# A change to a kernel

A Trainium2 kernel in raw Bass. Each change is traced through the code before it is run; then its result is given, and at the end why.

## The inputs

From the reference program:

~~~python
D_MODEL = 1024
BATCH = 1
SEQ = 512
DEPTH = 2
HEAD_DIM = 64
BLOCK = 128
EPS = 1e-6
FOX_HEADS = 4
MLA_HEADS = 4
MLA_Q_RANK = 256
MLA_KV_RANK = 128
MLA_NOPE_DIM = 64
MLA_ROPE_DIM = 32
MLA_V_DIM = 64
ROPE_THETA = 10000.0
SWA_HEADS = 4
SWA_KV_HEADS = 2
WINDOW = 128
DSA_HEADS = 4
DSA_IDX_HEADS = 8
DSA_IDX_DIM = 32
DSA_TOPK_MAX = 256
N_ALIBI = SWA_HEADS + DSA_HEADS
N_EXPERTS = 16
N_GROUPS = 4
EXPERTS_PER_GROUP = N_EXPERTS // N_GROUPS
TOP_K_EXPERTS = 2
D_EXPERT = 256
IN_SIZES = (
    FOX_HEADS * HEAD_DIM, FOX_HEADS * HEAD_DIM, FOX_HEADS * HEAD_DIM, FOX_HEADS,
    MLA_Q_RANK, MLA_KV_RANK, MLA_ROPE_DIM,
    SWA_HEADS * HEAD_DIM, SWA_KV_HEADS * HEAD_DIM, SWA_KV_HEADS * HEAD_DIM,
    DSA_HEADS * HEAD_DIM, HEAD_DIM, HEAD_DIM,
    DSA_IDX_HEADS * DSA_IDX_DIM, DSA_IDX_DIM, DSA_IDX_HEADS,
)
N_IN = sum(IN_SIZES)
D_MIX = FOX_HEADS * HEAD_DIM + MLA_HEADS * MLA_V_DIM + SWA_HEADS * HEAD_DIM + DSA_HEADS * HEAD_DIM
def setup_inputs(seed: int = 0) -> dict:
    key = jax.random.key(seed)
    ks = jax.random.split(key, 24)
    f32 = jnp.float32
    nrm = lambda k, shape, s: jax.random.normal(k, shape, f32) * s
    D = D_MODEL
    return {
        'x': nrm(ks[0], (BATCH, SEQ, D), 1.0),
        'c': nrm(ks[1], (BATCH, D), 1.0),
        'w_ada': nrm(ks[2], (DEPTH, D, 6 * D), 0.5 * D ** -0.5),
        'b_ada': nrm(ks[3], (DEPTH, 6 * D), 0.02),
        'g_norm1': 1.0 + nrm(ks[4], (DEPTH, D), 0.02),
        'w_in': nrm(ks[5], (DEPTH, D, N_IN), D ** -0.5),
        'b_forget': 1.0 + nrm(ks[6], (DEPTH, FOX_HEADS), 0.1),
        'g_q_mla': 1.0 + nrm(ks[7], (DEPTH, MLA_Q_RANK), 0.02),
        'w_q_up': nrm(ks[8], (DEPTH, MLA_Q_RANK, MLA_HEADS * (MLA_NOPE_DIM + MLA_ROPE_DIM)), MLA_Q_RANK ** -0.5),
        'g_kv_mla': 1.0 + nrm(ks[9], (DEPTH, MLA_KV_RANK), 0.02),
        'w_kv_up': nrm(ks[10], (DEPTH, MLA_KV_RANK, MLA_HEADS * (MLA_NOPE_DIM + MLA_V_DIM)), MLA_KV_RANK ** -0.5),
        'sinks': nrm(ks[11], (DEPTH, SWA_HEADS), 0.5),
        'w_out': nrm(ks[12], (DEPTH, D_MIX, D), D_MIX ** -0.5),
        'g_norm2': 1.0 + nrm(ks[13], (DEPTH, D), 0.02),
        'w_router': nrm(ks[14], (D, N_EXPERTS), D ** -0.5),
        'b_router': nrm(ks[15], (N_EXPERTS,), 0.01),
        'w_gate': nrm(ks[16], (DEPTH, N_EXPERTS, D, D_EXPERT), D ** -0.5),
        'w_up': nrm(ks[17], (DEPTH, N_EXPERTS, D, D_EXPERT), D ** -0.5),
        'w_down': nrm(ks[18], (DEPTH, N_EXPERTS, D_EXPERT, D), D_EXPERT ** -0.5),
        'g_final': 1.0 + nrm(ks[19], (D,), 0.02),
    }
def setup_inputs(seed=0):
    import zlib
    import numpy as np
    out = dict(_drawn_inputs(seed))
    spreads = {}
    factors = {'g_norm1': 2.819,
     'b_forget': 3.225,
     'g_q_mla': 8.0,
     'g_kv_mla': 4.598,
     'g_final': 8.053,
     'sinks': 8.0}
    for name, (base, spread) in spreads.items():
        noise = np.random.default_rng([zlib.crc32(name.encode()), seed]).standard_normal(out[name].shape)
        drawn = base * np.exp(spread * noise) if base else spread * noise
        out[name] = __import__('jax').numpy.asarray(drawn.astype(out[name].dtype))
    for name, factor in factors.items():
        out[name] = (out[name] * factor).astype(out[name].dtype)
    return out
~~~

## The kernel

This version passes the check below. Parts that the changes do not touch are left out, as marked.

~~~python
import concourse.bass as bass
from concourse import mybir
import math
import numpy as np
F32 = mybir.dt.float32
I32 = mybir.dt.int32
ALU = mybir.AluOpType
ACT = mybir.ActivationFunctionType
AX = mybir.AxisListType
P = 128
SEQ, D, DEPTH = 512, 1024, 2
TT = SEQ // P
KT = D // P
HD = 64
# ... lines 15 to 18 left out
NOPE, ROPE = 64, 32
# ... lines 20 to 32 left out
ROUNDS = 3
# ... lines 34 to 36 left out
FORCED, FIRST = 4, 2
SLOTS_OF = 5
STEPS = [("L", 0, (3, 4)), ("L", 1, (0, 1)), ("H", 4, (2,)), ("H", 5, (3,)), ("H", 6, (4,)), ("L", 2, (0, 1)), ("H", 7, (2,)),
         ("H", 8, (3,)), ("L", 3, (4, 0)), ("H", 9, (1,)), ("H", 10, (2,))]
LOOP_TILE, LOOP_SLOT = 11, 3
STATIC = len(STEPS)
TILES = STATIC + 1
LOOP_AT = STATIC - 1
LAST = STATIC - 1
LAST_TILE = STEPS[LAST][1]
# ... lines 47 to 56 stand in the diff
    return list(zip([tile + 4] if kind == "H" else [2 * tile, 2 * tile + 1], slots))
USERS = {q: [(r, e) for r in range(STATIC) for e, at in experts_of(r) if at == q] for q in range(SLOTS_OF)}
USERS[LOOP_SLOT] = USERS[LOOP_SLOT] + [(STATIC, NE - 1)]
def landings(t):
    return 16 * ((t + 1) // 2)
def nth_use(r, q):
    return [n for n, _ in USERS[q]].index(r) + 1
GROUPS = "ABCD"
UNITS = [(g, i, h) for g in GROUPS for i in range(TT) for h in range(HEADS)]
QUADS = [(g, i) for g in GROUPS for i in range(TT)]
# ... lines 67 to 77 left out
def plan(l):
# ... lines 79 to 112 left out
    if l < DEPTH - 1:
# ... lines 114 to 141 left out
def trunk(nc, x_in, c_in, w_ada, b_ada, g_norm1, w_in, b_forget, g_q_mla, w_q_up, g_kv_mla, w_kv_up, sinks,
# ... lines 143 to 148 left out
    tok = sb("tok", TT, D)
# ... lines 150 to 175 left out
    bada = sb("bada", P)
# ... lines 177 to 186 left out
    rstd = small[:, 20:24]
# ... lines 188 to 203 left out
    iota, before, token1 = route[:, 0:P], route[:, P:2 * P], route[:, 2 * P:2 * P + 2 * TT]
# ... lines 205 to 220 left out
    latent = tok[:, :, :].rearrange("p i n -> p (i n)")
# ... lines 222 to 231 left out
    late = tok[:, :, :].rearrange("p i n -> p (i n)")
# ... lines 233 to 246 left out
    last_sel, gate_diag = tflat[:, 0:SEQ], tflat[:, SEQ:SEQ + len(ON_PE) * P]
    norm_diag = pflat[:, 0:SEQ]
    junk = tflat[:, D:D + 512]
    kept_gate, last_ids, last_slot = tiny[:, 96:104], tiny[:, 104:108], tiny[:, 108:110]
    freed = shared[:, 2 * D + 6144:2 * D + 2 * 6144].rearrange("p (a n) -> p a n", n=D)
    choice = [[tok[:, 0, :], tok[:, 1, :]]] + [[freed[:, 2 * i, :], freed[:, 2 * i + 1, :]] for i in range(TT - 1)]
    final_gain = wbuf[:, 0:D]
    first_sel = pflat[:, 0:SEQ].rearrange("p (i n) -> p i n", i=TT)
    forced_at = selmask[:, 704:704 + TT * FIRST].rearrange("p (i e) -> p i e", e=FIRST)
    xg, ysb = [tok[:, s, :] for s in range(2)], [tok[:, 2 + s, :] for s in range(2)]
    xgT = [hT[:, 2 * s:2 * s + 2, :].rearrange("p a n -> p (a n)") for s in range(2)]
    key, unsorted, order, place, base, wide, excess, jump = [selmask[:, 512 + 16 * n:528 + 16 * n] for n in range(8)]
    beyond = selmask[:, 640:704].rearrange("p (e n) -> p e n", n=4)
    hidt = pflat[:, D:D + 256]
    sg = [tflat[:, D + 256 * s:D + 256 * (s + 1)] for s in range(2)]
    hid = [tflat[:, D + 512 + 256 * s:D + 512 + 256 * (s + 1)] for s in range(2)]
    mod_rows = nc.dram_tensor("mod_rows", [3, D], F32, kind="Internal").ap()
    norm_rows2 = nc.dram_tensor("norm_rows2", [SEQ, D], F32, kind="Internal").ap()
    y_rows = nc.dram_tensor("y_rows", [MAX_TILES * P, D], F32, kind="Internal").ap()
    banks = [nc.alloc_psum_tensor(f"bank{n}", [P, 512], F32) for n in range(8)]
    sem = nc.alloc_semaphore
    consts_landed, consts_set = sem("consts_landed"), sem("consts_set")
# ... lines 269 to 275 stand in the diff
    first_squares, first_root = sem("first_squares"), sem("first_root")
    first_rows = sem("first_rows")
    fin_rows = sem("fin_rows")
    norm1_landed, scale1_ready = sem("norm1_landed"), sem("scale1_ready")
    small_landed, nsink_ready = sem("small_landed"), sem("nsink_ready")
    ada_landed, ada_used = [sem(f"ada_landed{n}") for n in range(ADA_SLOTS)], sem("ada_used")
    row_ready, sum_used = sem("row_ready"), sem("sum_used")
    win_landed = [sem(f"win_landed{n}") for n in range(len(CHUNKS))]
    rope_landed, wout_landed = sem("rope_landed"), sem("wout_landed")
    psum_filled, act_drained, dve_drained = sem("psum_filled"), sem("act_drained"), sem("dve_drained")
    dve_step, act_step = sem("dve_step"), sem("act_step")
    parts_filled, root_ready, xhat_ready = sem("parts_filled"), sem("root_ready"), sem("xhat_ready")
# ... lines 288 to 301 left out
    choice_landed = [sem(f"choice_landed{n}") for n in range(TT)]
    combined = sem("combined")
    both = range(2)
    gu_landed = [[sem(f"gu_landed{l}{n}") for n in range(SLOTS_OF)] for l in range(DEPTH)]
    d_landed = [[sem(f"d_landed{l}{n}") for n in range(SLOTS_OF)] for l in range(DEPTH)]
    hidt_filled, hidt_ready = [[sem(f"{n}{l}") for l in range(DEPTH)] for n in ("hidt_filled", "hidt_ready")]
    idx_ready, y_cleared = [sem(f"idx_ready{l}") for l in range(DEPTH)], sem("y_cleared")
    xg_landed = [[sem(f"xg_landed{l}{n}") for n in both] for l in range(DEPTH)]
    xt_filled, xt_act, xt_dve = [[sem(f"{n}{l}") for l in range(DEPTH)] for n in ("xt_filled", "xt_act", "xt_dve")]
    gu_filled, silu_ready, hidden_ready = [[sem(f"{n}{l}") for l in range(DEPTH)] for n in ("gu_filled", "silu_ready", "hidden_ready")]
    down_filled, y_taken = [[sem(f"{n}{l}") for l in range(DEPTH)] for n in ("down_filled", "y_taken")]
    y_stored = [[sem(f"y_stored{l}{n}") for n in both] for l in range(DEPTH)]
# ... lines 314 to 320 stand in the diff
    index = {(l, name): n for n, (l, name, _) in enumerate(jobs)}
    drainer = {(l, name): engine for l, name, engine in jobs}
    ordinal, count, count_of = {}, {"act": 0, "dve": 0}, []
    for l, name, engine in jobs:
        count[engine] += 1
        ordinal[l, name] = count[engine]
        count_of = count_of[0:l] + [dict(count)]
    RING = 6
    now = [0]
# ... lines 330 to 363 left out
        return eng.value_load(turns_i[0:1, 0:1], min_val=1, max_val=OTHERS)
    CONSTS, SMALLS = 4, 18 + 2
    totals = {norm1_landed: 16, scale1_ready: 1, scale2_ready: 1, small_landed: SMALLS * 16, ada_used: ROUNDS * KT,
              row_ready: ROUNDS, sum_used: ROUNDS, rows_landed: 5 * 16, ranked: 1,
              rope_landed: 32, wout_landed: 16,
              parts_filled: TT + 1, parts_copied: TT + 1, root_ready: 2 * TT, xhat_ready: TT, relu_used: 3 * IDX_HEADS, topk_done: 3,
              cq_squared: 3, latents_ready: 1, krope_ready: 2 + HEADS, qrope_ready: 1, nsink_ready: 1,
              forget_ready: 1, softplus_ready: 1, shares_ready: len(QUADS),
              probs_ready: len(UNITS), o_filled: len(QUADS), o_drained: len(QUADS),
# ... lines 373 to 379 stand in the diff
        totals[landed] = 16
    for landed in ada_landed:
        totals[landed] = SLOT_OF.count(ada_landed.index(landed)) * 16
    totals[mod2_stored], totals[mod2_landed] = 48, 48
    totals[narrow_landed] = (len(INDEX_PARTS) - 1) * 16
    def need(eng, signal, n):
        eng.wait_ge(signal, now[0] * totals[signal] + n)
    with nc.Block() as block:
        @block.gpsimd
        def _(pool):
# ... lines 390 to 395 left out
            for l in range(DEPTH):
# ... lines 397 to 408 left out
                for h in range(HEADS):
                    nc.gpsimd.tensor_tensor(kBr[32 * h:32 * h + 32, :], krT[0:32, :], krS[0:32, :], ALU.add).then_inc(krope_ready, 1)
# ... lines 411 to 426 left out
                pool.wait_ge(y_cleared, 16 * (OTHERS + 1))
                need(pool, kept_ready, 2)
                pool.wait_ge(y_stored[l][1], 16 * (LOOP_AT // 2))
                pool.wait_ge(y_stored[l][0], turns * 16 + 16 * (LOOP_AT // 2))
                pool.sem_inc(pool_passed, 1)
                pool.wait_ge(xt_act[l], turns + TILES)
                pool.sem_inc(pool_passed, 1)
                for i in range(TT):
                    for c in range(2):
# ... lines 436 to 446 stand in the diff
            step = [0]
            def link(ins):
                step[0] += 1
                ins.then_inc(act_step, 1)
                act.wait_ge(act_step, step[0])
            def norm_root(i, squares, roots, n):
                nc.scalar.activation(tok[:, i, :], x[:, i, :], ACT.Square, accum_out=ss[:, i:i + 1]).then_inc(squares, 1)
                act.wait_ge(squares, n)
                nc.scalar.activation(rstd[:, i:i + 1], ss[:, i:i + 1], ACT.Sqrt, bias=epsc, scale=1.0 / D).then_inc(roots, 1)
            def half_squares(i, m, out, to):
                return nc.scalar.activation(to, x[:, i, m * 512:(m + 1) * 512], ACT.Square, accum_out=out[:, i:i + 1])
            def drain(name, *moves):
                wait_filled(act, name)
                for dst, src in moves:
                    last = nc.scalar.activation(dst, src, ACT.Copy)
                last.then_inc(act_drained, 1)
            def drain_pair(name, dst, m):
# ... lines 464 to 470 stand in the diff
            for l in range(DEPTH):
                now[0] = l
                need(act, scale1_ready, 1)
                for k in range(1, KT, 2):
                    wait_filled(act, ("h1", k))
                    nc.scalar.activation(hT[:, k, :], bank(("h1", k))[:, :], ACT.Identity,
                                         bias=modT[:, k:k + 1], scale=scaleT[:, k:k + 1]).then_inc(act_drained, 1)
                def relus(i, first):
                    for h in range(first, first + 4):
# ... lines 480 to 503 left out
                nc.scalar.activation(nsink, sinkb, ACT.Copy, scale=-1.0).then_inc(nsink_ready, 1)
                link(nc.scalar.activation(nbfg, bfg, ACT.Copy, scale=-1.0))
# ... lines 506 to 509 left out
                for name, dst, r in (("ssq", rq, QR), ("ssk", rk, KVR)):
                    wait_filled(act, name)
                    nc.scalar.activation(dst, bank(name)[:, :], ACT.Sqrt, bias=epsc, scale=1.0 / r).then_inc(act_drained, 1)
# ... lines 513 to 519 left out
                nc.scalar.activation(positive, z, ACT.Relu, bias=nbfg, scale=-1.0).then_inc(act_drained, 1)
                link(nc.scalar.activation(softplus, softplus, ACT.Exp, scale=-1.0))
# ... lines 522 to 535 left out
                def exps(u):
# ... lines 537 to 540 left out
                    nc.scalar.activation(t, t, ACT.Exp, bias=nmax[:, u:u + 1], scale=-1.0,
# ... lines 542 to 545 left out
                def keep_shares(q):
# ... lines 547 to 549 left out
                    nc.scalar.activation(share_of[q % 2], bank(("R", q))[:, 0:2 * P], ACT.Copy).then_inc(act_drained, 1)
# ... lines 551 to 567 left out
                def modulate2(dst, src, k):
                    return nc.scalar.activation(dst, src, ACT.Identity, bias=mod2[:, 1, k:k + 1], scale=mod2[:, 0, k:k + 1])
                def first_half(i, to):
                    link(half_squares(i, 0, half_ss, to))
                    link(nc.scalar.activation(half_bias[:, i:i + 1], half_ss[:, i:i + 1], ACT.Identity, bias=epsc, scale=1.0 / D))
                def second_half(i, to):
                    link(half_squares(i, 1, ss, to))
                    nc.scalar.activation(rstd[:, i:i + 1], ss[:, i:i + 1], ACT.Sqrt, bias=half_bias[:, i:i + 1],
                                         scale=1.0 / D).then_inc(root_ready, 1)
                def x_turned(i):
                    drain(("h2", i, 0), (hT[:, 0:4, i * P:(i + 1) * P], bank(("h2", i, 0))[:, :].rearrange("p (k n) -> p k n", k=4)))
                def copy_parts(name, n, at):
                    need(act, parts_filled, n)
                    nc.scalar.activation(parts[at], bank(name)[:, 0:P], ACT.Copy).then_inc(parts_copied, 1)
                copy_parts("rbias", 1, TT)
                for i in range(TT):
                    need(act, x_added, 2 * i + 1)
                    first_half(i, tok[:, i, 0:512])
# ... lines 586 to 591 left out
                    second_half(i, tok[:, i, 512:D])
# ... lines 593 to 629 left out
                    if r + 2 < TILES:
                        turned(r % 2, 2 * (r + 2) + 1)
                    store_tile(r)
                turns = turns_of(act)
                with act.Fori(0, turns) as j:
                    silu(0, j + (LOOP_AT + 1))
                    turned(0, j * 2 + (2 * TILES + 1))
                    act.wait_ge(y_taken[l], j * 2 + (2 * LOOP_AT + 2))
                    act.sem_inc(act_passed, 1)
                    store(bass.ds(j * P + LOOP_TILE * P, P), 0)
# ... lines 640 to 648 stand in the diff
            def link(ins):
                step[0] += 1
                ins.then_inc(dve_step, 1)
                dve.wait_ge(dve_step, step[0])
            def norm_rows(i, n, after, ready, roots):
                dve.wait_ge(roots, n)
                after(nc.vector.reciprocal(rstd[:, i:i + 1], rstd[:, i:i + 1]))
                nc.vector.tensor_scalar(tok[:, i, :], x[:, i, :], rstd[:, i:i + 1], None, ALU.mult).then_inc(ready, 1)
            def scale1():
                nc.vector.scalar_tensor_tensor(out=scaleT[:, 0:8], in0=modT[:, 8:16], scalar=1.0, in1=vecT[:, 0:8],
                                               op0=ALU.add, op1=ALU.mult).then_inc(scale1_ready, 1)
            def rank(dst, src, tmp):
                full = [P, src.shape[1], 4, 4]
                tmp = tmp.rearrange("p (g j) -> p g j", j=16).rearrange("p g (a b) -> p g a b", b=4)
                mine, other = src.unsqueeze(3).to_broadcast(full), src.unsqueeze(2).to_broadcast(full)
                link(nc.vector.tensor_tensor(tmp, other, mine, ALU.subtract))
# ... lines 665 to 671 stand in the diff
                norm_rows(i, i + 1, link, first_rows, first_root)
            def ada_step(b):
                need(dve, ada_landed[SLOT_OF[b]], 16 * (SLOT_OF[0:b].count(SLOT_OF[b]) + 1))
                total, k = ada_sum[b // KT], b % KT
                if k == 0:
                    nc.vector.tensor_scalar(total, ada_slot(b), cact[:, 0:1], None, ALU.mult).then_inc(ada_used, 1)
                else:
                    need(dve, ada_used, b)
                    nc.vector.scalar_tensor_tensor(out=total, in0=ada_slot(b), scalar=cact[:, k:k + 1], in1=total,
                                                   op0=ALU.mult, op1=ALU.add).then_inc(ada_used, 1)
# ... lines 682 to 684 left out
            def add_bias(at, turned, first):
                return nc.vector.tensor_tensor(modT[:, at:at + 16].rearrange("p (n j) -> p j n", j=4),
                                               turned.rearrange("p (j n r) -> p j n r", j=4, r=32)[:, :, :, 0],
                                               biasT[:, first:first + 16].rearrange("p (n j) -> p j n", j=4), ALU.add)
# ... lines 689 to 701 left out
            for l in range(DEPTH):
                now[0] = l
                need(dve, scale1_ready, 1)
                for k in range(0, KT, 2):
                    wait_filled(dve, ("h1", k))
                    nc.vector.tensor_scalar(hT[:, k, :], bank(("h1", k))[:, :], scaleT[:, k:k + 1], modT[:, k:k + 1],
                                            ALU.mult, ALU.add).then_inc(dve_drained, 1)
# ... lines 709 to 714 left out
                def index_sums(i, first):
                    sc = score[:, 0:P * (i + 1)]
                    for h in range(first, first + 4):
# ... lines 718 to 722 left out
                        else:
                            nc.vector.scalar_tensor_tensor(out=sc, in0=r, scalar=wi[:, i, h:h + 1], in1=sc,
                                                           op0=ALU.mult, op1=ALU.add).then_inc(relu_used, 1)
                        need(dve, relu_used, n + 1)
                def top(i):
                    at, w = P * (i * (i + 1) // 2 - 1), P * (i + 1)
                    sc = score[:, 0:w]
                    link(nc.vector.tensor_tensor(sc[:, i * P:w], sc[:, i * P:w], causal[:, SEQ - P:SEQ], ALU.add))
# ... lines 731 to 738 left out
                dve.wait_ge(consts_landed, CONSTS * 16)
# ... lines 740 to 752 left out
                link(nc.vector.reciprocal(rq, rq))
                link(nc.vector.reciprocal(rk, rk))
# ... lines 755 to 763 left out
                nc.vector.tensor_tensor_scan(decay, softplus, positive, 0.0, ALU.add, ALU.add).then_inc(forget_ready, 1)
# ... lines 765 to 772 left out
                nc.vector.tensor_tensor(qBr, rope1, rope2, ALU.add).then_inc(qrope_ready, 1)
                def scores(u):
# ... lines 775 to 785 left out
                    scale = (NOPE + ROPE) ** -0.5 if g == "B" else HD ** -0.5
                    wait_filled(dve, ("S", u))
                    nc.vector.tensor_tensor_reduce(t[:, 0:n], bank(("S", u))[:, 0:n], mask, -scale,
                                                   nsink[:, h:h + 1] if g == "C" else BIG, ALU.add, ALU.min,
# ... lines 790 to 805 left out
                nc.vector.scalar_tensor_tensor(out=scaleT[:, 8:16], in0=modT[:, 32:40], scalar=1.0, in1=vecT[:, 8:16],
                                               op0=ALU.add, op1=ALU.mult).then_inc(scale2_ready, 1)
# ... lines 808 to 815 left out
                for q, quad in enumerate(QUADS):
# ... lines 817 to 821 left out
                    if q % TT == TT - 1 and l < DEPTH - 1:
                        ada_step(2 * KT + q // TT)
                    need(dve, probs_ready, HEADS * (q + 1))
                    nc.vector.reciprocal(rsd[q % 2], sums[:, q * HEADS:(q + 1) * HEADS]).then_inc(shares_ready, 1)
# ... lines 826 to 838 left out
                def root(i):
                    need(dve, root_ready, i + 1)
                    link(nc.vector.reciprocal(rstd[:, i:i + 1], rstd[:, i:i + 1]))
                def logits(i):
                    wait_filled(dve, ("router", i))
                    nc.vector.scalar_tensor_tensor(out=rout[:, 6, i * NE:(i + 1) * NE], in0=bank(("router", i))[:, P:P + NE],
                                                   scalar=rstd[:, i:i + 1], in1=rbias[:, :], op0=ALU.mult, op1=ALU.add)\
# ... lines 846 to 848 left out
                def rows2(i):
                    nc.vector.tensor_scalar(tok[:, i, :].rearrange("p (k q) -> p q k", k=KT), x[:, i, :].rearrange("p (q k) -> p q k", k=KT),
                                            rstd[:, i:i + 1], None, ALU.mult).then_inc(rows2_ready, 1)
                def modulate2(dst, src, k):
                    return nc.vector.tensor_scalar(dst, src, mod2[:, 0, k:k + 1], mod2[:, 1, k:k + 1], ALU.mult, ALU.add)
                for i in range(TT):
                    for m in range(2):
# ... lines 856 to 864 left out
                        nc.vector.tensor_tensor(xs, xs, tring[:, n % 2, :], ALU.add).then_inc(x_added, 1)
                        if m == 0 and i < TT - 1 and l < DEPTH - 1:
# ... lines 867 to 882 left out
                    if i == 1 and l < DEPTH - 1:
# ... lines 884 to 889 left out
                link(nc.vector.tensor_tensor(r[1].rearrange("p (i e) -> p i e", e=NE), r[0].rearrange("p (i e) -> p i e", e=NE),
                                             brt.unsqueeze(1).to_broadcast([P, TT, NE]), ALU.add))
                rank(quads(r[2]), quads(r[1]), selmask[:, 0:256])
                link(nc.vector.scalar_tensor_tensor(out=r[3], in0=r[2], scalar=2.0, in1=r[1], op0=ALU.is_lt, op1=ALU.mult))
                link(nc.vector.tensor_reduce(r[4][:, 0:16], quads(r[3]), AX.X, ALU.add))
# ... lines 895 to 900 left out
                nc.vector.tensor_tensor(r[7], mk[:, 0, :], mk[:, 1, :], ALU.add).then_inc(chosen, 1)
                def of_choice(dst, src):
                    for c in range(2):
                        link(nc.vector.tensor_tensor(prod[:, c, :], mk[:, c, :], src, ALU.mult))
                    link(nc.vector.tensor_reduce(dst, prod.rearrange("p c (i e) -> p (c i) e", e=NE), AX.X, ALU.add))
                gates, den = tiny[:, 0:8], tiny[:, 8:12]
                of_choice(gates, r[0])
                link(nc.vector.tensor_tensor(den, gates[:, 0:TT], gates[:, TT:2 * TT], ALU.add))
                link(nc.vector.reciprocal(den, den))
                link(nc.vector.tensor_tensor(gates[:, 0:TT], gates[:, 0:TT], den, ALU.mult))
                nc.vector.tensor_tensor(gates[:, TT:2 * TT], gates[:, TT:2 * TT], den, ALU.mult).then_inc(gates_ready, 1)
                if l < DEPTH - 1:
# ... lines 913 to 916 left out
                link(nc.vector.scalar_tensor_tensor(out=forced_at, in0=by_expert(bank("pos")[:, 0:64]), scalar=1.0, in1=by_expert(r[7]),
                                                    op0=ALU.add, op1=ALU.mult))
# ... lines 919 to 924 left out
                if l < DEPTH - 1:
                    mod_drain(2)
                more, upto, first = tiny[:, 16:32], tiny[:, 32:48], tiny[:, 48:64]
                link(nc.vector.scalar_tensor_tensor(out=key, in0=cnt, scalar=-float(NE), in1=number, op0=ALU.mult, op1=ALU.add))
# ... lines 929 to 937 left out
                link(nc.vector.tensor_reduce(place, greater, AX.X, ALU.add))
                nc.vector.scalar_tensor_tensor(out=base, in0=place, scalar=8.0, in1=place, op0=ALU.max, op1=ALU.add)
# ... lines 940 to 944 left out
                link(nc.vector.tensor_reduce(more, beyond, AX.X, ALU.add))
                link(nc.vector.tensor_tensor_scan(upto, ones[:, 0:NE], more, 0.0, ALU.mult, ALU.add))
                link(nc.vector.tensor_tensor(first, upto, more, ALU.subtract))
                link(nc.vector.tensor_scalar(first, first, 2.0, float(2 * TILES + 7), ALU.mult, ALU.add))
                link(nc.vector.tensor_tensor(first, first, base, ALU.subtract))
                link(nc.vector.scalar_tensor_tensor(out=jump, in0=wide, scalar=-1.0 / HALF, in1=first, op0=ALU.mult, op1=ALU.add))
# ... lines 951 to 955 left out
                link(nc.vector.tensor_tensor(four(rowf), four(rowf), over(base), ALU.add))
                link(nc.vector.scalar_tensor_tensor(out=rowf, in0=rowf, scalar=float(HALF), in1=pos, op0=ALU.mult, op1=ALU.add))
                rows = tiny[:, 64:72]
                of_choice(rows, rowf)
                link(nc.vector.tensor_scalar(row_of, rows, -8.0 * HALF, None, ALU.add))
# ... lines 961 to 984 left out
                link(nc.vector.tensor_reduce(tiny[:, 88:88 + OTHERS], ends, AX.X, ALU.add))
# ... lines 986 to 988 left out
                nc.vector.tensor_scalar(turns_i, upto[:, NE - 1:NE], 1.0, None, ALU.add).then_inc(routed, 1)
                link(nc.vector.tensor_scalar(kept_gate, tiny[:, 72:80], float(LAST_TILE), None, ALU.not_equal))
                nc.vector.scalar_tensor_tensor(out=kept_row, in0=rows, scalar=-8.0 * HALF, in1=kept_gate,
                                               op0=ALU.add, op1=ALU.mult).then_inc(kept_ready, 1)
                nc.vector.tensor_tensor(kept_gate, kept_gate, gates, ALU.mult).then_inc(kept_ready, 1)
                wait_filled(dve, "inv")
                nc.vector.tensor_scalar(token_of, inverted[:, 0:MAX_TILES], -1.0, 0.0, ALU.add, ALU.max)\
                    .then_inc(tokens_ready, 1)
                nc.vector.tensor_scalar(last_slot[:, 0:1], inverted[:, LAST_TILE:LAST_TILE + 1], -1.0, None, ALU.add)
# ... lines 998 to 1006 left out
                def spread_plan():
                    wait_drained(dve, "inv")
                    link(nc.vector.tensor_scalar(last_ids, multiples, -1.0, last_slot[:, 0:1], ALU.mult, ALU.add))
# ... lines 1010 to 1012 left out
                    need(dve, kept_ready, 2)
                    for n, (i, c) in enumerate(ON_PE):
                        last = nc.vector.tensor_scalar(gate_diag[:, n * P:(n + 1) * P], ident[:, :],
                                                       kept_gate[:, c * TT + i:c * TT + i + 1], None, ALU.mult)
# ... lines 1017 to 1034 left out
                with dve.Fori(0, turns) as j:
                    hidden(0, j + (LOOP_AT + 1))
                    turned(0, j * 2 + (2 * TILES + 2))
                    dve.wait_ge(y_stored[l][0], j * 16 + 16 * (LOOP_AT // 2))
                    dve.sem_inc(dve_passed, 1)
                    output(0, j * 2 + (2 * LOOP_AT + 1))
                need(dve, last_silu, 1)
                nc.vector.tensor_tensor(hid[1], banks[3][:, 256:512], sg[1], ALU.mult).then_inc(last_hidden, 1)
                dve.wait_ge(y_stored[l][1], 16 * (LOOP_AT // 2))
                for m in range(2):
# ... lines 1045 to 1067 stand in the diff
                    else:
                        dve.wait_ge(consts_landed, (CONSTS + 1) * 16)
                        nc.vector.scalar_tensor_tensor(out=tok[:, i, :], in0=x[:, i, :], scalar=rstd[:, i:i + 1],
# ... lines 1071 to 1085 stand in the diff
                if l < DEPTH - 1:
                    wait_drained(dve, ("mod", 2))
                    dve.wait_ge(norm1_landed, (l + 2) * 16)
                    scale1()
        @block.tensor
        def _(pe):
            def mm(dst, lhsT, rhs, first=True, last=True):
                return nc.tensor.matmul(dst, lhsT, rhs, start=first, stop=last)
            def features(name, rows, w, rhs, kt):
                wait_bank(pe, name)
# ... lines 1096 to 1105 left out
            def turn_rows(name, k):
                turn(name, [(bank(name)[:, i * P:(i + 1) * P], tok[:, i, k * P:(k + 1) * P], P) for i in range(TT)])
# ... lines 1108 to 1113 left out
                last.then_inc(sum_used, 1)
            def turn_mods(r):
                need(pe, row_ready, r + 1)
                turn(("mod", r), [(bank(("mod", r))[:, j * P:(j + 1) * P], ada_row[:, j * P:(j + 1) * P], P) for j in range(4)])
            now[0] = 0
            pe.wait_ge(crep_ready, 1)
            for k in range(KT):
                pe.wait_ge(first_ada_landed[k], 16)
                for n in range(4):
                    last = mm(banks[6][32 * n:32 * n + 32, :], crep[:, k, :], first_slot(k)[:, n * 512:(n + 1) * 512],
# ... lines 1124 to 1131 stand in the diff
                        turn_rows(("h1", m), m)
            pe.wait_ge(first_row_ready, 1)
            pe.wait_ge(first_bias_ready, 1)
            for j in range(4):
                last = nc.tensor.transpose(banks[7][:, j * P:(j + 1) * P], ada_row[:, j * P:(j + 1) * P], ident[:, :])
            last.then_inc(first_rows_turned, 1)
            pe.wait_ge(consts_set, 5)
            for l in range(DEPTH):
                now[0] = l
                if l == 0:
                    for k in range(RING, KT):
                        turn_rows(("h1", k), k)
                else:
                    for k in range(RING):
                        wait_bank(pe, ("h1", k))
                    for i in range(TT):
                        pe.wait_ge(xhat_ready, (l - 1) * TT + i + 1)
                        for k in range(RING):
                            last = norm_turn(k, i)
                            if i == TT - 1:
                                last.then_inc(psum_filled, 1)
                    for k in range(RING, KT):
                        wait_bank(pe, ("h1", k))
                        for i in range(TT):
                            last = norm_turn(k, i)
                        last.then_inc(psum_filled, 1)
                need(pe, win_landed[0], 16)
                wait_bank(pe, ("qi", 0))
# ... lines 1160 to 1186 left out
                turn("bias", [(bank("bias")[:, 0:48], bada[0:48, :], 48)])
# ... lines 1188 to 1362 left out
                if l < DEPTH - 1:
# ... lines 1364 to 1374 left out
                if l < DEPTH - 1:
                    turn_mods(2)
                need(pe, first_sel_ready, 1)
                for half in range(2):
                    for k in range(4):
                        at = (4 * half + k) * P
                        for i in range(TT):
                            last = mm(banks[6 + half][:, k * P:(k + 1) * P], tok[:, i, at:at + P], first_sel[:, i, :], i == 0, i == TT - 1)
# ... lines 1383 to 1491 left out
                for m in range(2):
                    for f in range(2):
                        last = mm(banks[6 + m][:, :], hid[1][:, f * P:(f + 1) * P], d[:, f, m * 512:(m + 1) * 512], f == 0, f == 1)
                    last.then_inc(last_filled, 1)
                need(pe, last_ready, 1)
                plan_of = {key: [n for n, (i, c) in enumerate(ON_PE) if i == key[0]] for key in BACK}
                def from_last(i, m):
                    need(pe, last_y, m + 1 if BACK_BANK[m][i] < 6 else 2)
                    last = mm(banks[BACK_BANK[m][i]][:, :], last_sel[:, i * P:(i + 1) * P], ysb[1][:, m * 512:(m + 1) * 512],
                              True, not plan_of[i, m])
                    if not plan_of[i, m]:
                        last.then_inc(spread_back, 1)
                def from_choices(i, m):
                    need(pe, choice_landed[i], 32)
                    for n in plan_of[i, m]:
                        last = mm(banks[BACK_BANK[m][i]][:, :], gate_diag[:, n * P:(n + 1) * P],
                                  choice[i][ON_PE[n][1]][:, m * 512:(m + 1) * 512], False, n == plan_of[i, m][-1])
                    last.then_inc(spread_back, 1)
                for i, m in BACK[0:4]:
                    from_last(i, m)
# ... lines 1512 to 1520 stand in the diff
                return b_ada[bass.ds(l, 1)].rearrange("a (r n) -> (a r) n", n=P)[first:last, :]
            def layer(l, t):
                return t[bass.ds(l, 1)]
            def flat(l, t, pattern, **kw):
                return layer(l, t).rearrange(pattern, **kw)
            def load_columns(l, n):
                columns, at = flat(l, w_in, "a (k p) n -> p (a k) n", p=P), 0
                for first, cols in INDEX_PARTS if n == 0 else [(CHUNK_AT[n], CHUNKS[n][1])]:
                    sp.dma_start(slot(n, CHUNKS[n][1])[:, :, at:at + cols], columns[:, :, first:first + cols],
# ... lines 1530 to 1534 left out
            def load_small(l):
                wq = flat(l, w_q_up, "a (k p) (h e) -> p (a k) h e", p=P, h=HEADS)
                wkv = flat(l, w_kv_up, "a p (h b e) -> p (a h) b e", h=HEADS, b=2)
                sp.dma_start(bada[0:32, :], flat_bias(l, 2 * D // P, 48)).then_inc(small_landed, 16)
                sp.dma_start(bada[32:48, :], flat_bias(min(l + 1, DEPTH - 1), 0, 16)).then_inc(small_landed, 16)
# ... lines 1540 to 1549 left out
                                 wq[:, k, :, NOPE:]).then_inc(small_landed, 16)
                    for a in range(2):
                        sp.dma_start(wq_s[:, k, :].rearrange("p (h b e) -> p h b e", h=HEADS, b=2)[:, :, a, :],
                                     wq[:, k, :, NOPE + 16 * (1 - a):NOPE + 16 * (2 - a)],
                                     allow_slow_non_contiguous=True).then_inc(small_landed, 16)
                sp.dma_start(wk_n[:, :].rearrange("p (h e) -> p h e", h=HEADS), wkv[:, :, 0, :]).then_inc(small_landed, 16)
                sp.dma_start(wk_v[:, :].rearrange("p (h e) -> p h e", h=HEADS), wkv[:, :, 1, :]).then_inc(small_landed, 16)
            sp.dma_start(cT, c_in.rearrange("b (k p) -> p (b k)", p=P), allow_slow_non_contiguous=True).then_inc(c_landed, 16)
            def load_first_ada(k):
                sp.dma_start(first_slot(k), w_ada[0:1].rearrange("a k n -> (a k) n")[k * P:(k + 1) * P, 0:2 * D])\
# ... lines 1560 to 1566 stand in the diff
            load_columns(0, 0)
            def load_constants(late):
                for dst, src in [[(route[:, :], k_route), (causal[:, :], k_causal)],
                                 [(wr[:, :, 0:NE], w_router.rearrange("(k p) e -> p k e", p=P)),
                                  (brt, b_router.rearrange("(a e) -> a e", a=1).partition_broadcast(P))]][late]:
                    sp.dma_start(dst, src, allow_slow_non_contiguous=True).then_inc(consts_landed, 16)
            def load_rows():
                sp.dma_start(windowh, k_window).then_inc(rows_landed, 16)
                for h in range(HEADS):
                    sp.dma_start(alibi[32 * h:32 * h + 1, :], k_rows[h:h + 1, :]).then_inc(rows_landed, 16)
            sp.wait_ge(first_used, 2)
            for l in range(DEPTH):
# ... lines 1579 to 1590 left out
                for landed in choice_landed if l else []:
                    sp.wait_ge(landed, l * totals[landed])
# ... lines 1593 to 1635 left out
                if l < DEPTH - 1:
# ... lines 1637 to 1647 left out
                if l < DEPTH - 1:
# ... lines 1649 to 1654 left out
                if l < DEPTH - 1:
# ... lines 1656 to 1659 left out
                def store_rows(i):
                    need(sp, rows2_ready, i + 1)
                    sp.dma_start(norm_rows2[i * P:(i + 1) * P, :], tok[:, i, :]).then_inc(rows2_stored, 16)
                for i in range(TT - 1):
                    store_rows(i)
                if l < DEPTH - 1:
# ... lines 1666 to 1695 left out
                with sp.Fori(0, turns) as j:
                    e = sp.value_load(expert_of[0:1, bass.ds(j + (NE - 1), 1)], min_val=0, max_val=NE - 1)
                    after = sp.value_load(free_after_i[0:1, bass.ds(j, 1)], min_val=1, max_val=STATIC + OTHERS)
                    sp.wait_ge(gu_filled[l], after)
                    sp.sem_inc(sp_passed, 1)
                    load_gu(e, LOOP_SLOT)
                    sp.wait_ge(down_filled[l], after * 2)
                    sp.sem_inc(sp_passed, 1)
                    load_d(e, LOOP_SLOT)
                sp.wait_ge(down_filled[l], 2 * LOOP_AT)
# ... lines 1706 to 1713 stand in the diff
        "sinks", "w_out", "g_norm2", "w_router", "b_router", "w_gate", "w_up", "w_down", "g_final"]
def kernel(**inputs):
    import concourse.bacc as _bacc
    from concourse.bass_utils import run_bass_kernel_spmd as _run
    nc = _bacc.Bacc("TRN2", target_bir_lowering=False, num_devices=1)
    arrays, args = {}, []
    given = {name: np.ascontiguousarray(inputs[name]) for name in _INS}
    given.update(constants())
    for name, a in given.items():
        arrays[f"in_{name}"] = a
# ... lines 1724 to 1728 left out
~~~

## The check

Each version is built for the chip and then run in the instruction-level simulator with its race detector on. The run must end, and the outputs must be finite and agree with the reference within bounds. A version can fail by a data race, a semaphore race, a deadlock, NaN or inf, wrong values, a read of memory that it has not written, or a refusal by the build. The simulator fills memory that was never written with NaN and refuses most reads of bytes that still belong to an earlier tile. The race detector takes semaphore waits and drains, with what follows from them, as order. Queue order serves between TensorE's matmuls and transposes, except in the row-tile case below; on another engine it does not order a compute instruction's write after an earlier compute instruction's read, whatever the distance. It also counts as data races, when nothing orders them, two engines on one PSUM bank and 32-partition quadrant, reads included; two matmuls from different row tiles of one tiling mode into one bank and quadrant; and two Pool instructions in which different Q7 cores both read or both write the same 16 partitions, the cores being counted from each operand's start partition. A wait on an engine's compute instruction covers its earlier compute instructions. Most reads of SBUF or PSUM bytes last written under another tensor's name are refused, padding included.

## Change 1, to the kernel above

~~~diff
--- before.py
+++ after.py
@@ -47,10 +47,12 @@
 OTHERS = 8
 MAX_TILES = TILES + OTHERS
 COLUMNS = MAX_TILES + 1
-ON_PE = [(2, 1), (TT - 1, 0), (TT - 1, 1)]
+ON_PE = [(2, 0), (2, 1)]
+ON_POOL = TT - 1
+GAINED = 2
 BACK = [(0, 0), (1, 0), (0, 1), (1, 1), (2, 0), (2, 1), (3, 0), (3, 1)]
 BACK_BANK = [[0, 1, 2, 6], [3, 4, 5, 7]]
-SUMS = [(0, 0), (1, 0), (0, 1), (1, 1), (2, 0), (2, 1), (3, 0), (3, 1)]
+SUMS = [(i, m) for i in range(4) for m in range(2)]
 LIGHT = [r for r, (kind, _, _) in enumerate(STEPS) if kind == "L"]
 def experts_of(r):
     kind, tile, slots = STEPS[r]
@@ -269,7 +271,7 @@
     stored = sem("stored")
     rows_landed, shares_ready = sem("rows_landed"), sem("shares_ready")
     c_landed, c_ready, first_bias_ready = sem("c_landed"), sem("c_ready"), sem("first_bias_ready")
-    first_ada_landed, first_bada_landed = [sem(f"first_ada_landed{n}") for n in range(KT)], sem("first_bada_landed")
+    first_ada_landed = [sem(f"first_ada_landed{n}") for n in range(KT)]
     x_landed, crep_ready = sem("x_landed"), sem("crep_ready")
     first_row_ready, first_rows_turned = sem("first_row_ready"), sem("first_rows_turned")
     first_used, first_turned = sem("first_used"), sem("first_turned")
@@ -314,7 +316,7 @@
     tokens_ready, kept_ready, last_ready = sem("tokens_ready"), sem("kept_ready"), sem("last_ready")
     last_gu_filled, last_silu, last_hidden = sem("last_gu_filled"), sem("last_silu"), sem("last_hidden")
     last_filled, last_y, spread_back = sem("last_filled"), sem("last_y"), sem("spread_back")
-    choices_added = sem("choices_added")
+    choice_scaled, pool_added, gained, fin_act = sem("choice_scaled"), sem("pool_added"), sem("gained"), sem("fin_act")
     first_sel_ready = sem("first_sel_ready")
     sp_passed, pool_passed, dve_passed, pe_passed, act_passed = [sem(f"{e}_passed") for e in ("sp", "pool", "dve", "pe", "act")]
     jobs = [(l, name, engine) for l in range(DEPTH) for name, engine in plan(l)]
@@ -373,7 +375,7 @@
               diag_ready: 1, wrs_ready: 1, logits_ready: TT, scores_ready: 1, x_added: 2 * TT, gates_ready: 1, rows2_ready: TT,
               rows2_stored: 16 * TT, chosen: 1, onehots_ready: 1, routed: 1, first_sel_ready: 1, combined: 2 * TT,
               tokens_ready: 1, kept_ready: 2, last_ready: 1, last_gu_filled: 1, last_silu: 1, last_hidden: 1,
-              last_filled: 2, last_y: 2, spread_back: 2 * TT, choices_added: 2 * TT - len(ON_PE)}
+              last_filled: 2, last_y: 2, spread_back: 2 * TT, pool_added: 2, choice_scaled: 2}
     for landed in choice_landed:
         totals[landed] = 32
     for landed in win_landed:
@@ -436,11 +438,20 @@
                         pool.indirect_dma_start(choice[i][c], None, y_rows,
                                                 bass.IndirectOffsetOnAxis(ap=kept_row[:, c * TT + i:c * TT + i + 1], axis=0))\
                             .then_inc(choice_landed[i], 16)
+                for c in range(2):
+                    need(pool, choice_scaled, c + 1)
+                    nc.gpsimd.tensor_tensor(x[:, ON_POOL, :], x[:, ON_POOL, :], choice[ON_POOL][c], ALU.add).then_inc(pool_added, 1)
+                    need(pool, pool_added, c + 1)
                 pool.wait_ge(xg_landed[l][1], landings(TILES - 1))
                 pool.wait_ge(xg_landed[l][0], turns * 16 + landings(TILES - 2))
                 pool.sem_inc(pool_passed, 1)
                 for landed in choice_landed:
                     need(pool, landed, 32)
+                if l == DEPTH - 1:
+                    pool.wait_ge(consts_landed, (CONSTS + 1) * 16)
+                    for i in range(GAINED):
+                        need(pool, combined, 2 * i + 2)
+                        nc.gpsimd.tensor_tensor(tok[:, i, :], x[:, i, :], final_gain, ALU.mult).then_inc(gained, 1)
                 need(pool, combined, 2 * TT)
         @block.scalar
         def _(act):
@@ -464,7 +475,7 @@
                 drain(name, (dst[:, m, :], bank(name)[:, :]))
             act.wait_ge(c_landed, 16)
             nc.scalar.activation(cact, cT, ACT.Silu).then_inc(c_ready, 1)
-            act.wait_ge(x_landed, 2 * 16)
+            act.wait_ge(x_landed, 3 * 16)
             act.wait_ge(consts_set, 5)
             for i in range(TT):
                 norm_root(i, first_squares, first_root, i + 1)
@@ -640,9 +651,18 @@
                 need(act, last_gu_filled, 1)
                 nc.scalar.activation(sg[1], banks[3][:, 0:256], ACT.Silu).then_inc(last_silu, 1)
                 nc.scalar.activation(table_warm, epsc, ACT.Sqrt)
+                need(act, kept_ready, 2)
+                need(act, choice_landed[ON_POOL], 32)
+                for c in range(2):
+                    nc.scalar.activation(choice[ON_POOL][c], choice[ON_POOL][c], ACT.Copy,
+                                         scale=kept_gate[:, c * TT + ON_POOL:c * TT + ON_POOL + 1]).then_inc(choice_scaled, 1)
                 for n, (i, m) in enumerate(SUMS):
                     need(act, combined, n + 1)
                     (second_half if m else first_half)(i, junk)
+                    if l == DEPTH - 1 and (i, m) in ((2, 1), (3, 1)):
+                        act.wait_ge(gained, i - 1)
+                        act.wait_ge(xhat_ready, l * TT + i - 1)
+                        nc.scalar.activation(tok[:, i - 2, :], tok[:, i - 2, :], ACT.Copy, scale=rstd[:, i - 2:i - 1]).then_inc(fin_act, 1)
         @block.vector
         def _(dve):
             step = [0]
@@ -665,7 +685,7 @@
                 link(nc.vector.tensor_tensor(tmp, tmp, at_tie.unsqueeze(1).to_broadcast(full), ALU.is_gt))
                 link(nc.vector.tensor_reduce(dst, tmp, AX.X, ALU.add))
             dve.wait_ge(c_ready, 1)
-            dve.wait_ge(x_landed, 2 * 16)
+            dve.wait_ge(x_landed, 3 * 16)
             nc.vector.tensor_reduce(collect[:, :], ident[:, :].rearrange("p (j a e) -> p a e j", j=4, a=2)[:, 0], AX.X, ALU.add)
             nc.vector.tensor_copy(crep, cact.unsqueeze(2).to_broadcast([P, KT, 32])).then_inc(crep_ready, 1)
             for i in range(TT):
@@ -1045,23 +1065,26 @@
                     need(dve, last_filled, m + 1)
                     nc.vector.tensor_tensor(ysb[1][:, m * 512:(m + 1) * 512], banks[6 + m][:, :],
                                             gtB[:, m * 512:(m + 1) * 512], ALU.mult).then_inc(last_y, 1)
-                added = [0]
                 def add_choices(i):
                     need(dve, choice_landed[i], 32)
                     for c in range(2):
-                        if (i, c) not in ON_PE:
-                            added[0] += 1
-                            nc.vector.scalar_tensor_tensor(out=x[:, i, :], in0=choice[i][c],
-                                                           scalar=kept_gate[:, c * TT + i:c * TT + i + 1],
-                                                           in1=x[:, i, :], op0=ALU.mult, op1=ALU.add).then_inc(choices_added, 1)
-                            need(dve, choices_added, added[0])
+                        if (i, c) not in ON_PE and i != ON_POOL:
+                            link(nc.vector.scalar_tensor_tensor(out=x[:, i, :], in0=choice[i][c],
+                                                                scalar=kept_gate[:, c * TT + i:c * TT + i + 1],
+                                                                in1=x[:, i, :], op0=ALU.mult, op1=ALU.add))
                 def add_last(n, i, m):
                     need(dve, spread_back, BACK.index((i, m)) + 1)
+                    if i == ON_POOL:
+                        need(dve, pool_added, 2)
                     xs = x[:, i, m * 512:(m + 1) * 512]
                     nc.vector.tensor_tensor(xs, banks[BACK_BANK[m][i]][:, :], xs, ALU.add).then_inc(combined, 1)
                 def normed(i):
                     dve.wait_ge(root_ready, l * totals[root_ready] + TT + i + 1)
-                    link(nc.vector.reciprocal(rstd[:, i:i + 1], rstd[:, i:i + 1]))
+                    root_of = nc.vector.reciprocal(rstd[:, i:i + 1], rstd[:, i:i + 1])
+                    if l == DEPTH - 1 and i < GAINED:
+                        root_of.then_inc(xhat_ready, 1)
+                        return
+                    link(root_of)
                     if l < DEPTH - 1:
                         nc.vector.tensor_scalar(norm_diag[:, i * P:(i + 1) * P], ident[:, :], rstd[:, i:i + 1], None, ALU.mult)\
                             .then_inc(xhat_ready, 1)
@@ -1071,15 +1094,14 @@
                                                        in1=final_gain, op0=ALU.mult, op1=ALU.mult).then_inc(fin_rows, 1)
                 add_choices(0)
                 add_last(0, 0, 0)
+                add_last(1, 0, 1)
                 add_choices(1)
-                for n in range(1, 4):
-                    add_last(n, *SUMS[n])
-                add_choices(2)
-                for n in range(4, 6):
-                    add_last(n, *SUMS[n])
+                add_last(2, 1, 0)
+                add_last(3, 1, 1)
                 normed(0)
+                add_last(4, 2, 0)
                 normed(1)
-                for n in range(6, 8):
+                for n in range(5, 8):
                     add_last(n, *SUMS[n])
                 normed(2)
                 normed(3)
@@ -1124,8 +1146,7 @@
                               k == 0, k == KT - 1)
                 last.then_inc(first_used, 1)
                 if k == 2:
-                    pe.wait_ge(x_landed, 2 * 16)
-                    pe.wait_ge(first_bada_landed, 16)
+                    pe.wait_ge(x_landed, 3 * 16)
                     nc.tensor.transpose(banks[7][:, 0:16], bada[0:16, :], ident[0:16, 0:16]).then_inc(first_turned, 1)
                     pe.wait_ge(first_rows, TT)
                     for m in range(RING):
@@ -1512,9 +1533,8 @@
                 for i in range(2, TT):
                     for m in range(2):
                         from_last(i, m)
-                for i in range(2, TT):
-                    for m in range(2):
-                        from_choices(i, m)
+                for m in range(2):
+                    from_choices(2, m)
         @block.sync
         def _(sp):
             def flat_bias(l, first, last):
@@ -1560,7 +1580,7 @@
                     .then_inc(first_ada_landed[k], 16)
             sp.dma_start(x[:, :, :], x_in.rearrange("b (i p) d -> p (b i) d", p=P)).then_inc(x_landed, 16)
             sp.dma_start(ident[:, :], k_ident).then_inc(x_landed, 16)
-            sp.dma_start(bada[0:16, :], flat_bias(0, 0, 16)).then_inc(first_bada_landed, 16)
+            sp.dma_start(bada[0:16, :], flat_bias(0, 0, 16)).then_inc(x_landed, 16)
             load_norm1(0)
             for k in range(KT):
                 load_first_ada(k)
@@ -1706,8 +1726,8 @@
                 if l < DEPTH - 1:
                     load_columns(l + 1, 0)
             sp.dma_start(final_gain, g_final.rearrange("(a n) -> a n", a=1).partition_broadcast(P)).then_inc(consts_landed, 16)
-            for i in range(TT):
-                sp.wait_ge(fin_rows, i + 1)
+            for i, signal, n in ((0, fin_act, 1), (2, fin_rows, 1), (1, fin_act, 2), (3, fin_rows, 2)):
+                sp.wait_ge(signal, n)
                 sp.dma_start(out.rearrange("b (i p) d -> p (b i) d", p=P)[:, i, :], tok[:, i, :]).then_inc(stored, 16)
             sp.wait_ge(stored, 16 * TT)
 _INS = ["x", "c", "w_ada", "b_ada", "g_norm1", "w_in", "b_forget", "g_q_mla", "w_q_up", "g_kv_mla", "w_kv_up",
~~~

### Trace

1. Hunks in order.
- Constants: `ON_PE` becomes (2,0),(2,1). `ON_POOL`=3 and `GAINED`=2 are new. `BACK` stays, and `SUMS` is respelled.
- `first_bada_landed` goes.
- `choices_added` goes. `choice_scaled`, `pool_added`, `gained` and `fin_act` come.
- Totals: `pool_added` 2, `choice_scaled` 2.
- Pool: two adds of choice[3][c] into x[:,3,:], then in the last layer products into tok[:,0..1,:].
- Act: `x_landed` waits 48. It scales choice[3] in place, and in the last layer scales tok[:,0..1,:] by rstd.
- DVE: `x_landed` 48. `add_choices` skips tile 3, `add_last` waits for `pool_added`, `normed` returns early for i<2 in the last layer, and the order of sums changes.
- PE: `x_landed` 48. `from_choices` is called only for i=2.
- SP: the bias row posts `x_landed`, and the output order is 0, 2, 1, 3 over two semaphores.

2. `x_landed`. Three DMAs (x, ident, bada) each add 16, for a total of 48. Every waiter shown (Act, DVE, PE) asks for 3*16, the full count, so partial increments of three in-flight DMAs cannot mislead. PE's read of `bada[0:16, :]` is covered by `pe.wait_ge(x_landed, 3 * 16)`.

3. `SUMS`. The comprehension gives (0,0),(0,1),(1,0),(1,1),(2,0),(2,1),(3,0),(3,1), while the old list began (0,0),(1,0),(0,1),(1,1). So the order did change. The DVE calls are add_last(0,0,0), (1,0,1), (2,1,0), (3,1,1), (4,2,0), then 5..7 from `SUMS`: (2,1),(3,0),(3,1). The combined count therefore matches the new `SUMS`, and Act's `need(act, combined, n + 1)` reads the right half of x. For i=0, second_half follows combined 2, and for i=1 combined 4. These agree with the Pool's `2 * i + 2`.

4. Tile 3 on Act and Pool. Act waits for `kept_ready` 2 and `choice_landed[ON_POOL]` 32, then scales choice[3][0] and [1] (freed 4 and 5) in place. Both operands are SBUF and the scale is a [P,1] slice, legal for ACTIVATE. Pool waits for `choice_scaled` c+1 and adds SBUF to SBUF, which is legal for GpSimd. Its second add waits for its own first through `need(pool, pool_added, c + 1)`. Are DVE's later writes of x[:,3,:] ordered? `if i == ON_POOL: need(dve, pool_added, 2)` orders them. At l=1 the thresholds are 2+1 and 2+2, matching the totals.

5. Could the new waits form a cycle? Act reaches them after `last_silu`, which DVE needs. Pool's adds depend only on Act and the gathers. PE's spread depends on `last_y` and the landings. DVE waits for Pool's adds only from n=6 on. In the last layer Act at (2,1) waits for `gained` 1, for which Pool needs combined 2 and the final gain, and for `xhat_ready` 4+1, posted by normed(0) after root_ready 4+4+1, which Act posts at n=1. At (3,1) it waits for `gained` 2 and `xhat_ready` 6, posted by normed(1) after Act's n=3. None of these need anything later on Act. No cycle shows.

6. tok rows in the last layer. Pool writes tok[:,0] after combined 2 and tok[:,1] after combined 4. Both are choice[0], last read by DVE's linked add_choices(0), ahead of combined 1. PE now reads only choice[2], which is freed 2 and 3. Act's scale waits for both Pool's product and DVE's reciprocal. SP waits for `fin_act` 1 for row 0 and `fin_act` 2 for row 1. `fin_rows` 1 is row 2 and 2 is row 3, because normed(0) and normed(1) return early. These match.

7. PE spread, with the new `ON_PE`. plan_of is [0,1] for (2,0) and (2,1), and empty for every other key. In `from_last`, `if not plan_of[i, m]: last.then_inc(spread_back, 1)`. Walking the calls:
- BACK[0:4]: (0,0),(1,0),(0,1),(1,1) post 1, 2, 3, 4.
- from_last(2,0) into bank 2: no increment, group left open.
- from_last(2,1) into bank 5: no increment.
- from_last(3,0) into bank 6: plan empty, posts 5.
- from_last(3,1) into bank 7: posts 6.
- from_choices(2,0): waits for `choice_landed[2]` 32, two matmuls into bank 2, posts 7.
- from_choices(2,1): two matmuls into bank 5, posts 8.
In the old code both i=2 and i=3 had plans, so all four posts came from `from_choices` in BACK order.

8. What does DVE wait for? `need(dve, spread_back, BACK.index((i, m)) + 1)`: (2,0) asks for 5, (2,1) for 6, (3,0) for 7, (3,1) for 8. `BACK` still lists (2,0),(2,1) before (3,0),(3,1). So add_last(4,2,0) is released by the post from (3,0). At that point bank 2 holds only the from_last product, and the two gate_diag matmuls of from_choices(2,0) are still to be issued.

9. Could another wait order DVE behind those matmuls? Before n=4 DVE waits for choice_landed[0] and [1], spread_back 1..5 and root_ready for tile 0. Act's root depends on combined and not on post 7. PE's from_choices(2,0) waits only for the gather, not for DVE. So the DVE read of bank 2 and the PE write of bank 2 on all four quadrants are unordered both ways. The same holds for bank 5 at n=5 with threshold 6. The PSUM page says two engines on one bank and quadrant need a semaphore guard, and that the chip does not arbitrate.

10. Does it also damage values? If DVE reads first, both choices of tile 2 are lost from x[:,2,:], and `ON_PE` keeps DVE from adding them. That is a consequence of the same early release. Tile 3 waits too late rather than too early, which is harmless. At l=1 the base is 8 and the pattern repeats.

11. Weighing. The `x_landed` merge, the Pool path, the final scaling and the output order hold on the printed lines. The spread_back numbering does not: posts 5 and 6 belong to tile 3, while the waits take them for tile 2. The missing order is there on every schedule, first in layer 0, and precedes any comparison of outputs. The forecast is a data race on PSUM bank 2 between the matmuls of from_choices(2, 0) and DVE's add_last(4, 2, 0), with wrong values as the runner-up.

Verdict before the run: it fails with a data race (chance of passing: 3 in 100).

### Result

The version failed with a data race.

~~~text
PsumBankConflict: PSUM bank conflict (core 0): DVE READ(bank2) and the earlier PE WRITE(bank2) both use PSUM bank 2, partitions 0-31, and nothing orders them: the earlier instruction is PE instruction #1510 and engine DVE is only synchronized with PE instructions through #1507.
Prior Instruction I-5983 :  PE Matmult out=[dt.float32@bank2_set:[[512, 128], [1, 512]]] in=[dt.float32@shared_set+11264:[[20752, 128], [1, 512]], dt.float32@tring_set+640:[[2048, 128], [1, 128]]] start_tensor_calc=False stop_tensor_calc=True tile_size=(128, 128) tile_position=(0, 0)  update:S[spread_back]++1
Current Instruction I-2798 : DVE TensorTensor wait:S[spread_back]>=5 out=[dt.float32@x_set+2048:[[4096, 128], [1, 512]]] in=[dt.float32@bank2_set:[[512, 128], [1, 512]], dt.float32@x_set+2048:[[4096, 128], [1, 512]]] op=AluOpType.add  update:S[combined]++1
~~~

## Trying a fix

Steps 7 to 9: DVE I-2798 waits `spread_back` 5, posted for (3,0); PE #1510 still writes bank 2, and #1507 is the covered limit. `BACK` must follow posting order. Likely same slip: early `normed(0)` releases layer 1's turns onto banks 2 and 5 before DVE reads.

~~~diff
--- before.py
+++ after.py
@@ -51,5 +51,5 @@
 ON_POOL = TT - 1
 GAINED = 2
-BACK = [(0, 0), (1, 0), (0, 1), (1, 1), (2, 0), (2, 1), (3, 0), (3, 1)]
+BACK = [(0, 0), (1, 0), (0, 1), (1, 1), (3, 0), (3, 1), (2, 0), (2, 1)]
 BACK_BANK = [[0, 1, 2, 6], [3, 4, 5, 7]]
 SUMS = [(i, m) for i in range(4) for m in range(2)]
@@ -1166,4 +1166,5 @@
                     for k in range(RING):
                         wait_bank(pe, ("h1", k))
+                    pe.wait_ge(combined, (l - 1) * totals[combined] + 2 * (TT - 1))
                     for i in range(TT):
                         pe.wait_ge(xhat_ready, (l - 1) * TT + i + 1)
~~~

DVE now asks for 7 and 8 for tile 2, and 5 and 6 for tile 3, as PE posts them. The wait for `combined` 6 puts layer 1's turns behind the reads of banks 0 to 5. It makes no cycle, because PE has already issued all eight posts. The remaining risk is a left-out wait that protects `choice[3]` from later loads without covering Pool's new reads. Chance of passing: 80 in 100.

The patched version passed the check.

The run confirms the `BACK` order; the patched version was not run on a chip. The patch cures the fault and keeps the change. The extra `combined` wait was not tested alone: "Likely same slip" is a guess, since `wait_bank` and the banks of the `("h1", k)` turns are left out; it would also be a second fault, of what `normed(0)` releases, and not of the numbering of the posts. It gives up an overlap: layer 1's first turns all wait for 6, although of banks 0 to 5 only 2 and 5 are still unread when `normed(0)` posts.

## Why change 1 failed

The check's rule decides: two engines on one PSUM bank and quadrant must be ordered, and a wait on the count `spread_back` names only a position in the order of posts. Before the change tiles 2 and 3 both had plans, so `from_choices` made the last four posts in `BACK` order. The PSUM page of the Trainium skill gives error 1004 and mostly wrong data for the reader where the two accesses meet in time. Where DVE reads before the matmuls, tile 2 loses its choices, so a chip can be harmed either way.

The trace in hindsight. The forecast was right, and by the right cause: steps 7 and 8 decided it by walking the posts against `BACK.index`, and step 9 rightly found no other wait that orders the pair.

Step 5 is false in "root_ready 4+4+1". `totals[root_ready]` is 2*TT = 8, so at l=1 `normed(0)` waits for 8+4+1 = 13. Its conclusion of no cycle stands.

Step 1's "`SUMS` is respelled" was put right by step 3: the order changed.

The trace never asked what moving `normed(0)` ahead of `add_last(4, 2, 0)` releases on PE in layer 1. The patched version guards that with a wait for `combined` 6; no run shows whether `wait_bank` already did.

To carry over. When a change alters which instructions post a shared counting semaphore, or in what order, list the posts in issue order again and compare each consumer's index-based threshold. When a post that releases the next layer moves ahead of PSUM reads, check which banks it lets TensorE overwrite.
